# A change to a kernel

A Trainium2 kernel in raw Bass. Each change is traced through the code before it is run; then its result is given, and at the end why.

## The inputs

From the reference program:

~~~python
D_MODEL = 1024
BATCH = 1
SEQ = 256
DEPTH = 1
DEC_BATCH = 1
DEC_SEQ = 64
PAST_LEN = 128
CHUNK = 64
SSM_HEADS = 16
SSM_HEAD_DIM = 64
D_SSM = SSM_HEADS * SSM_HEAD_DIM
SSM_GROUPS = 2
D_STATE = 128
CONV_W = 4
D_CONV = D_SSM + 2 * SSM_GROUPS * D_STATE
SSD_CHUNK = CHUNK
ATT_HEADS = 8
ATT_HEAD_DIM = 64
D_ATT = ATT_HEADS * ATT_HEAD_DIM
LEFT_CHUNKS = 8
ATT_LEFT = LEFT_CHUNKS * CHUNK
BAND = ATT_LEFT + CHUNK
REL_CLIP = 128
ATT_SCALE = ATT_HEAD_DIM ** -0.5
D_MIX = D_SSM + D_ATT
D_IN_PROJ = D_SSM + D_CONV + SSM_HEADS + 3 * D_ATT
N_EXPERTS = 32
TOP_K = 4
D_FF = D_MODEL
SWIGLU_ALPHA = 1.702
SWIGLU_LIMIT = 7.0
MOE_BLOCK = 128
EPS = 1e-5
kernel_name = "hybrid_ssd_chunkattn_moe_stream_step"
_drawn_inputs = setup_inputs
def setup_inputs(seed: int = 0) -> dict:
    key = jax.random.key(seed)
    ks = jax.random.split(key, 25)
    f32 = jnp.float32
    nrm = lambda k, shape, s: jax.random.normal(k, shape, f32) * s
    att_rows = min(ATT_LEFT, PAST_LEN)
    dt0 = jnp.exp(jax.random.uniform(ks[10], (DEPTH, SSM_HEADS), f32, math.log(1e-3), math.log(1e-1)))
    return {
        'x_prompt': nrm(ks[0], (BATCH, SEQ, D_MODEL), 1.0),
        'x_sample': nrm(ks[1], (DEC_BATCH, DEC_SEQ, D_MODEL), 1.0),
        'cache_k': nrm(ks[2], (DEPTH, DEC_BATCH, att_rows, ATT_HEADS, ATT_HEAD_DIM), 1.0),
        'cache_v': nrm(ks[3], (DEPTH, DEC_BATCH, att_rows, ATT_HEADS, ATT_HEAD_DIM), 1.0),
        'state_conv': nrm(ks[4], (DEPTH, DEC_BATCH, CONV_W - 1, D_CONV), 1.0),
        'state_ssm': nrm(ks[5], (DEPTH, DEC_BATCH, SSM_HEADS, SSM_HEAD_DIM, D_STATE), 0.1),
        'norm_mix_g': 1.0 + nrm(ks[6], (DEPTH, D_MODEL), 0.02),
        'w_in': nrm(ks[7], (DEPTH, D_MODEL, D_IN_PROJ), D_MODEL ** -0.5),
        'conv_w': nrm(ks[8], (DEPTH, CONV_W, D_CONV), CONV_W ** -0.5),
        'conv_b': nrm(ks[9], (DEPTH, D_CONV), 0.02),
        'dt_bias': dt0 + jnp.log(-jnp.expm1(-dt0)),
        'a_log': jnp.log(jax.random.uniform(ks[11], (DEPTH, SSM_HEADS), f32, 1.0, 16.0)),
        'd_skip': 1.0 + nrm(ks[12], (DEPTH, SSM_HEADS), 0.1),
        'ssm_norm_g': 1.0 + nrm(ks[13], (DEPTH, D_SSM), 0.02),
        'att_norm_g': 1.0 + nrm(ks[14], (DEPTH, D_ATT), 0.02),
        'rel_bias_table': nrm(ks[15], (DEPTH, ATT_HEADS, 2 * REL_CLIP + 1), 0.1),
        'w_out': nrm(ks[16], (DEPTH, D_MIX, D_MODEL), D_MIX ** -0.5),
        'norm_ffn_g': 1.0 + nrm(ks[17], (DEPTH, D_MODEL), 0.02),
        'w_router': nrm(ks[18], (DEPTH, D_MODEL, N_EXPERTS), D_MODEL ** -0.5),
        'b_router': nrm(ks[19], (DEPTH, N_EXPERTS), 0.01),
        'w_gate_up': nrm(ks[20], (DEPTH, N_EXPERTS, D_MODEL, 2 * D_FF), D_MODEL ** -0.5),
        'b_gate_up': nrm(ks[21], (DEPTH, N_EXPERTS, 2 * D_FF), 0.02),
        'w_down': nrm(ks[22], (DEPTH, N_EXPERTS, D_FF, D_MODEL), D_FF ** -0.5),
        'b_down': nrm(ks[23], (DEPTH, N_EXPERTS, D_MODEL), 0.02),
        'norm_final_g': 1.0 + nrm(ks[24], (D_MODEL,), 0.02),
    }
def setup_inputs(seed=0):
    import zlib
    import numpy as np
    out = dict(_drawn_inputs(seed))
    spreads = {}
    factors = {'b_gate_up': 6.84, 'b_down': 7.736, 'norm_final_g': 2.837}
    for name, (base, spread) in spreads.items():
        noise = np.random.default_rng([zlib.crc32(name.encode()), seed]).standard_normal(out[name].shape)
        drawn = base * np.exp(spread * noise) if base else spread * noise
        out[name] = jnp.asarray(drawn.astype(out[name].dtype))
    for name, factor in factors.items():
        out[name] = (out[name] * factor).astype(out[name].dtype)
    return out
~~~

## The kernel

This version passes the check below. Parts that the changes do not touch are left out, as marked.

~~~python
import numpy as np
import concourse.bass as bass
from concourse import mybir
from contextlib import ExitStack
D = 1024
SP, SS = 256, 64
HEADS, P_HEAD, NSTATE, GROUPS = 16, 64, 128, 2
D_SSM = HEADS * P_HEAD
D_CONV = D_SSM + 2 * GROUPS * NSTATE
TAPS = 4
AH, AD = 8, 64
D_ATT = AH * AD
# ... lines 13 to 19 left out
NEG = -1.0e30
ROWS = [128, 128, 64]
# ... lines 22 to 24 left out
TCOL = [0, 128, 256]
TC = 320
# ... lines 27 to 30 left out
SLOTS, SLOT = 6, 4096
# ... lines 32 to 36 left out
W_IN_CHUNKS = [C_XBC, C_XBC + 512, C_XBC + 1024, C_Z, C_Z + 512, C_Q, C_Q + 512, C_Q + 1024]
N_IN, N_OUT = len(W_IN_CHUNKS), 3
# ... lines 39 to 46 left out
LANE_MIX = (9, 17)
SSD_PARTS, OUT_PARTS = 10, 16
def build(nc, x_prompt, x_sample, cache_k, cache_v, state_conv, state_ssm,
# ... lines 50 to 60 left out
    with ctx:
# ... lines 62 to 65 left out
        ring = sb("ring", [128, SLOTS, SLOT])
# ... lines 67 to 80 left out
        before = sb("before", [1, NE], i32)
# ... lines 82 to 112 left out
        mixS = late_slot[:, 0:8 * TC].rearrange("p (k n) -> p k n", n=TC)
        mixA = late_slot[:, 8 * TC:12 * TC].rearrange("p (k n) -> p k n", n=TC)
# ... lines 115 to 118 left out
        xn = view(r3, 0, NT, D)
        ot = xn[:, :, 0:D_ATT]
# ... lines 121 to 137 left out
        bias = view(r6, 0, AH, 256)
# ... lines 139 to 192 left out
        stat = sb("stat", [128, 24])
# ... lines 194 to 201 left out
        PS = ctx.enter_context(nc.psum_tensor("PS", [128, 8, 512], f32))
        table_d = nc.dram_tensor("bias_table_clipped", (AH, 383), f32)
# ... lines 204 to 215 left out
        xres_in = [sem(f"xres_in{t}") for t in range(NT)]
        w_full = [sem(f"w_full{i}") for i in range(SLOTS)]
        block = ctx.enter_context(nc.Block())
        def bank(b, rows=128):
            return PS[0:rows, b, :]
        def bc(ap, *shape):
            return ap.to_broadcast(list(shape))
        def slot_of(chunk):
            return chunk % FRONT_SLOTS
        def front_arrival(chunk):
            return 16 * (chunk // FRONT_SLOTS + 1)
# ... lines 227 to 229 left out
        def _(sp):
            def load(slot, k, src):
                sp.dma_start(ring[:, slot, :].rearrange("p (k n) -> p k n", k=k), src).then_inc(w_full[slot], 16)
            def wait_used(i):
                if i < 3:
                    sp.wait_ge(s["proj_mm"], 4 * i + 4)
                elif i < 5:
                    sp.wait_ge(s["proj_mm"], 12 + NT * (i - 2))
                elif i < N_IN:
                    sp.wait_ge(s["lane_mm"], (LANE_Q, LANE_K, LANE_V)[i - 5])
                elif i < N_IN + 2:
                    sp.wait_ge(s["out_mm"], SSD_PARTS)
                else:
                    sp.wait_ge(s["out_mm"], OUT_PARTS)
            for t in range(2):
                sp.dma_start(x[:, t, :], x_prompt[0, 128 * t:128 * t + 128, :]).then_inc(x_in[t], 16)
            sp.dma_start(x[0:SS, 2, :], x_sample[0, :, :]).then_inc(x_in[2], 16)
# ... lines 247 to 252 left out
            for j in range(N_OUT):
                wait_used(N_IN + j - FRONT_SLOTS)
                load(slot_of(N_IN + j), 4, wo[:, 4 * j:4 * j + 4, :])
            def load_expert(e, c):
# ... lines 257 to 260 left out
                rows = w[bass.ds(e, 1)].rearrange("a (h p k) n -> p (a h) k n", h=2, p=128)
                load(EXPERT_SLOT[c], k, rows[:, h, k0:k0 + k, :])
            for c in range(GU_CHUNKS + DN_CHUNKS):
# ... lines 264 to 269 stand in the diff
                first = sp.value_load(before[0:1, bass.ds(e, 1)], min_val=1, max_val=MAX_BLOCKS)
                for c in range(GU_CHUNKS + DN_CHUNKS):
                    sp.wait_ge(s[used[c]], first)
                    load_expert(e, c)
            for t in range(2):
                sp.wait_ge(s["fin_ready"], t + 1)
                sp.dma_start(y_prompt[0, 128 * t:128 * t + 128, :], xn[:, t, :]).then_inc(s["y_out"], 16)
            sp.wait_ge(s["fin_ready"], 3)
            sp.dma_start(y_sample[0, :, :], xn[0:SS, 2, :]).then_inc(s["y_out"], 16)
            sp.wait_ge(s["y_out"], 48)
            sp.wait_ge(s["ktv_out"], 6 * 16)
            sp.wait_ge(s["cso_out"], 2 * 16)
            sp.wait_ge(s["sout_out"], 2 * 16)
        @block.gpsimd
        def _(pool):
            g = nc.gpsimd
            npc = [0]
            def step(ins):
                npc[0] += 1
                ins.then_inc(s["pchain"], 1)
                pool.wait_ge(s["pchain"], npc[0])
# ... lines 291 to 308 left out
            g.memset(stat[:, :], 1.0).then_inc(s["consts"], 1)
# ... lines 310 to 314 left out
            late(brt[:, :], b_router[0:1, :].to_broadcast([128, NE]))
            pool.dma_start(s_raw, state_ssm[0, 0].rearrange("(c a) p n -> (a p) c n", a=2)).then_inc(s["sraw_in"], 16)
# ... lines 317 to 322 stand in the diff
                else:
                    pool.wait_ge(s["hst_ev"], 2)
                pool.dma_start(dst[0, 0].rearrange("(c a) p n -> (a p) c n", a=2), s_out[n]).then_inc(s["sout_out"], 16)
            def residual(t):
                pool.wait_ge(s["sqrt2"], t + 1)
                if t < 2:
                    pool.wait_ge(s["lane_mm"], LANE_MIX[t])
                else:
                    pool.wait_ge(s["turn_mm"], 1)
                src = x_prompt[0, 128 * t:128 * t + 128, :] if t < 2 else x_sample[0, :, :]
                pool.dma_start(x[0:ROWS[t], t, :], src).then_inc(xres_in[t], 16)
            def bias_rows(m, arrived):
                for part in PART_ROWS:
                    pool.dma_start(b_gu[part:part + NE, m, :], b_gate_up[0][:, D * m:D * m + D]).then_inc(arrived, 16)
# ... lines 337 to 340 left out
            pool.wait_ge(s["lane_ev"], LANES)
# ... lines 342 to 366 left out
            for t in (1, 2):
# ... lines 368 to 370 left out
                g.tensor_tensor(xrest[:, cols], xn[:, t, cols], xb[t][:, 0, cols], ALU.subtract).then_inc(s["rest_ready"], 1)
# ... lines 372 to 378 left out
        def _(act):
            a = nc.scalar
            ac_n = [0]
            def step(ins):
                ac_n[0] += 1
                ins.then_inc(s["achain"], 1)
                act.wait_ge(s["achain"], ac_n[0])
# ... lines 386 to 397 left out
            for t in range(NT):
# ... lines 399 to 401 left out
                a.activation(stat[0:rows, 3 + t:4 + t], stat[0:rows, t:t + 1], ACT.Sqrt,
                             scale=1.0 / D, bias=stat[0:rows, 10:11]).then_inc(s["ssq"], 1)
# ... lines 404 to 408 left out
            act.wait_ge(s["ext_out"], 1)
            act.dma_start(table_d.ap(), ext[:, :]).then_inc(s["ext_out"], 16)
            act.wait_ge(s["ext_out"], 17)
# ... lines 412 to 428 left out
            a.activation(dtt[:, :, :], dtt[:, :, :], ACT.Ln, bias=1.0).then_inc(s["ln_done"], 1)
# ... lines 430 to 439 left out
            def feature_out(c):
                a.activation(qk[:, c, :], PS[:, lane(), 0:HC], ACT.Copy).then_inc(s["lane_ev"], 1)
            def values_out(t):
                copy_rows(vt, t, slice(0, 512), lane()).then_inc(s["lane_ev"], 1)
            def keys_out(t):
                a.activation(kt[0:ROWS[t], t, :], PS[0:ROWS[t], lane(), :], ACT.Copy).then_inc(s["lane_ev"], 1)
            def mixed(t, k, b, at):
                return a.activation(mixS[:, k, TCOL[t]:TCOL[t] + ROWS[t]], PS[:, b, at:at + ROWS[t]], ACT.Identity,
                                    scale=gout[:, k:k + 1])
            def mixed_out(t, q):
# ... lines 450 to 452 left out
                last.then_inc(s["lane_ev"], 1)
            def state_rows(n, q, b):
                return a.activation(s_out[n][:, 4 * q:4 * q + 4, :], bank(b).rearrange("p (k n) -> p k n", k=4), ACT.Copy)
            def decays(t):
# ... lines 457 to 459 left out
                a.activation(edec[:, t, 32:48], PS[:, 0, 32:48], ACT.Exp).then_inc(s["ed_ready"], 1)
            def segments_exp(i):
                rows = ROWS[i // 2]
                act.wait_ge(s["seg_mm"], i + 1)
                if i > 1:
                    act.wait_ge(s["y_mm"], i - 1)
                a.activation(ee2[i % 2][0:rows, :, 0:rows], seg_ps(PS, rows), ACT.Exp).then_inc(s["seg_exp"], 1)
            def norm_ssd(t):
                rows = ROWS[t]
                ss = stat[0:rows, 12 + 3 * t:14 + 3 * t]
                act.wait_ge(s["y_ev"], 2 * t + 2)
                for q in range(2):
                    step(a.activation(sq[0:rows], z[0:rows, t, 512 * q:512 * q + 512], ACT.Square, accum_out=ss[:, q:q + 1]))
                a.activation(ss, ss, ACT.Sqrt, scale=1.0 / 512, bias=stat[0:rows, 10:11]).then_inc(s["sqrt2"], 1)
            def norm_att(t):
                rows = ROWS[t]
                ss = stat[0:rows, 14 + 3 * t:15 + 3 * t]
                act.wait_ge(s["o_ready"], 2 * t + 2)
                step(a.activation(sq[0:rows], ot[0:rows, t, :], ACT.Square, accum_out=ss))
                a.activation(ss, ss, ACT.Sqrt, scale=1.0 / 512, bias=stat[0:rows, 10:11]).then_inc(s["sqrt5"], 1)
            def attended_out(t):
# ... lines 481 to 487 stand in the diff
                t, rows = i // 2, ROWS[i // 2]
                nk = (128, 256, PAST + SS)[t]
                act.wait_ge(s["mx_ready"], i + 1)
                for h in range(4):
                    last = a.activation(sc[0:rows, h, 0:nk], sc[0:rows, h, 0:nk], ACT.Exp,
                                        bias=mx[0:rows, h:h + 1], accum_out=sm[0:rows, h:h + 1])
# ... lines 494 to 508 left out
            act.wait_ge(s["cso_out"], 2 * 16)
# ... lines 510 to 515 left out
            values_out(1)
            segments_exp(5)
# ... lines 518 to 549 stand in the diff
            a.activation(b_gu3[:, D:2 * D], b_gu[:, 1, :], ACT.Copy).then_inc(s["b_hi"], 1)
            norm_att(0)
            exponents(3)
            act.wait_ge(s["sout_out"], 16)
# ... lines 554 to 561 stand in the diff
                act.wait_ge(s["out_ev"], (12, 14, OUT_PARTS)[t])
                step(a.activation(squares[0:rows], x[0:rows, t, :], ACT.Square, accum_out=stat[0:rows, t:t + 1]))
                a.activation(stat[0:rows, 3 + t:4 + t], stat[0:rows, t:t + 1], ACT.Sqrt,
                             scale=1.0 / D, bias=stat[0:rows, 10:11]).then_inc(s["sqrt3"], 1)
            def high_parts(t):
                act.wait_ge(s["xn_ready"], t + 1)
                a.activation(xb[t][:, 0, :], xn[:, t, :], ACT.Copy).then_inc(s["hi_ready"], 1)
# ... lines 569 to 571 left out
            def normalised_rows(t):
                rows = ROWS[t]
                act.wait_ge(s["rstd_ready"], t)
                a.activation(xn[0:rows, t, :], x[0:rows, t, :], ACT.Identity, scale=stat[0:rows, 6 + t:7 + t])\
                    .then_inc(s["xn_ready"], 1)
            def half_turned(t):
                rows = ROWS[t]
                act.wait_ge(s["hf_mm"], 2 * t + 2)
# ... lines 580 to 587 stand in the diff
            half_turned(1)
            normalised_rows(1)
# ... lines 590 to 600 left out
            a.activation(xe, bank(3), ACT.Copy).then_inc(s["xe_ev"], 1)
# ... lines 602 to 605 left out
            with act.Fori(0, total) as b:
                act.wait_ge(s["g_ready"], b + 1)
                a.activation(sg, ug, ACT.Sigmoid, scale=ALPHA).then_inc(s["sig_ready"], 1)
# ... lines 609 to 612 left out
                a.activation(xe, bank(3), ACT.Copy).then_inc(s["xe_ev"], 1)
                act.wait_ge(s["at_mm"], b + 1)
                a.activation(at.rearrange("p a b c -> p (a b c)"), bank(4), ACT.Copy).then_inc(s["at_ev"], 1)
                act.wait_ge(s["d_mm"], b + 1)
                a.activation(yy2[:, 0, :], bank(2), ACT.Copy).then_inc(s["yy_ready"], 1)
            for t in range(NT):
# ... lines 619 to 621 left out
                a.activation(stat[0:ROWS[t], 3 + t:4 + t], stat[0:ROWS[t], t:t + 1], ACT.Sqrt,
                             scale=1.0 / D, bias=stat[0:ROWS[t], 10:11]).then_inc(s["sqrt4"], 1)
        @block.vector
        def _(dve):
            v = nc.vector
            vc = [0]
            def step(ins):
                vc[0] += 1
                ins.then_inc(s["vchain"], 1)
                dve.wait_ge(s["vchain"], vc[0])
            dve.wait_ge(s["consts"], 1)
            v.memset(stat[:, 10:11], EPS).then_inc(s["eps_ready"], 1)
# ... lines 634 to 654 left out
            v.tensor_copy(ext[:, 256:383], bc(tab[:, 2 * CLIP:NREL], AH, 127)).then_inc(s["ext_out"], 1)
# ... lines 656 to 672 left out
            v.tensor_copy(ckT[:, :, :], bank(7).rearrange("p (k n) -> p k n", k=4)).then_inc(s["ck_ready"], 1)
            for q in range(2):
                dve.wait_ge(s["sraw_mm"], q + 1)
                v.tensor_copy(hst_s[:, 512 * q:512 * q + 512], bank(5 + q)).then_inc(s["sraw_ev"], 1)
# ... lines 677 to 704 left out
            def segments(i):
                t, gg, rows = i // 2, i % 2, ROWS[i // 2]
# ... lines 707 to 709 left out
            def operands(i):
                t, gg, rows = i // 2, i % 2, ROWS[i // 2]
                hs = slice(8 * gg, 8 * gg + 8)
                xdt, xw, ee = xdt2[i % 2], xw2[i % 2], ee2[i % 2]
                if gg == 0:
                    dve.wait_ge(s["ed_ready"], t + 1)
# ... lines 716 to 718 left out
                    ins.then_inc(s["gm_ready"], 1)
                    dve.wait_ge(s["gm_ready"], t + 1)
                step(v.tensor_tensor(xdt[0:rows], xh(i), bc(dt[0:rows, t, hs].unsqueeze(2), rows, 8, P_HEAD), ALU.mult))
                v.tensor_tensor(xw[0:rows], xdt[0:rows],
                                bc(edec[0:rows, t, 16 + 8 * gg:24 + 8 * gg].unsqueeze(2), rows, 8, P_HEAD), ALU.mult)\
                    .then_inc(s["xw_ready"], 1)
                if i < 5:
                    dve.wait_ge(s["seg_mm"], i + 1)
                    segments(i + 1)
                dve.wait_ge(s["seg_exp"], i + 1)
# ... lines 729 to 734 stand in the diff
                v.tensor_copy(cso[0:6, 512 * i:512 * i + 512], PS[0:6, 5 + i, :]).then_inc(s["cso_ready"], 1)
            operands(0)
            for i in range(6):
                t, gg, rows = i // 2, i % 2, ROWS[i // 2]
                hs = slice(8 * gg, 8 * gg + 8)
                if i < 5:
# ... lines 741 to 746 stand in the diff
                hh = (hst, hst_s)[t // 2][:, 512 * gg:512 * gg + 512].rearrange("p (h d) -> p h d", d=P_HEAD)
                step(v.tensor_tensor(acc[0:rows], acc[0:rows], heads(4, rows), ALU.add))
                if t:
                    step(v.tensor_tensor(yo[0:rows], heads(5, rows),
                                         bc(edec[0:rows, t, 8 * gg:8 * gg + 8].unsqueeze(2), rows, 8, P_HEAD), ALU.mult))
                    step(v.tensor_tensor(hh, hh, bc(edec[:, t, 32 + 8 * gg:40 + 8 * gg].unsqueeze(2), 128, 8, P_HEAD), ALU.mult))
                    v.tensor_tensor(hh, hh, heads(6, 128), ALU.add).then_inc(s["yb_free"], 1)
# ... lines 754 to 758 left out
                v.tensor_tensor(zh, acc[0:rows], zh, ALU.mult).then_inc(s["y_ev"], 1)
                if i in (3, 5):
                    u = (i - 3) // 2
# ... lines 762 to 768 stand in the diff
                nk, b0 = ((128, 128), (256, 0), (PAST + SS, 0))[t]
                dve.wait_ge(s["qk_mm"], i + 1)
                if i:
                    dve.wait_ge(s["pT_mm"], i)
                step(v.scalar_tensor_tensor(
                    sc[0:rows, :, 0:nk],
                    PS[0:rows, 2 * (i % 2):2 * (i % 2) + 2, :].rearrange("p b (h n) -> p (b h) n", h=2)[:, :, 0:nk],
                    float(AD) ** -0.5, backwards(bias[0:rows, 4 * hg:4 * hg + 4, :], 255 - b0, nk), ALU.mult, ALU.add))
                if i:
                    sums_turned(i - 1)
                v.tensor_reduce(mx[0:rows, :], sc[0:rows, :, 0:nk], axis=X, op=ALU.max, negate=True)\
                    .then_inc(s["mx_ready"], 1)
            def sums_turned(i):
                if i:
                    dve.wait_ge(s["o_ready"], i)
                step(v.reciprocal(rs[:, :], sm[:, :]))
            def attended(i):
                t, hg, rows = i // 2, i % 2, ROWS[i // 2]
                dve.wait_ge(s["pv_mm"], i + 1)
                v.tensor_tensor(ot[0:rows, t, 256 * hg:256 * hg + 256].rearrange("p (h b d) -> p b h d", b=2, d=AD),
                                PS[0:rows, 6, 0:256].rearrange("p (b h d) -> p b h d", b=2, d=AD),
                                bc(rs[0:rows, :].rearrange("p (b h) -> p b h", b=2).unsqueeze(3), rows, 2, 2, AD),
                                ALU.mult).then_inc(s["o_ready"], 1)
            def weights_turned(i):
                rows, nt = ROWS[i // 2], 8 if i > 1 else 4
                dve.wait_ge(s["pT_mm"], i + 1)
# ... lines 795 to 859 stand in the diff
            dve.wait_ge(s["sqrt5"], 2)
            step(v.reciprocal(stat[:, 17:18], stat[:, 17:18]))
# ... lines 862 to 868 stand in the diff
                return v.reciprocal(stat[0:rows, 6 + t:7 + t], stat[0:rows, 3 + t:4 + t])
            def normalised_rows(t):
                rows = ROWS[t]
                v.tensor_scalar(xn[0:rows, t, :], x[0:rows, t, :], stat[0:rows, 6 + t:7 + t], None, ALU.mult)\
                    .then_inc(s["xn_ready"], 1)
            def rest(t, cols):
                dve.wait_ge(s["hi_ready"], t + 1)
                dve.wait_ge(s["xb_ready"], t)
                v.tensor_tensor(xrest[:, cols], xn[:, t, cols], xb[t][:, 0, cols], ALU.subtract).then_inc(s["rest_ready"], 1)
# ... lines 878 to 880 left out
            def turned(t):
                rows = ROWS[t]
                for h in range(2 if t == 2 else 1):
                    dve.wait_ge(s["hf_mm"], 2 * t + h + 1)
                    last = v.tensor_copy(hfT[t][:, 4 * h:4 * h + 4, :],
                                         PS[:, hf_banks(t)[h], :].rearrange("p (k n) -> p k n", k=4)[:, :, 0:rows])
                last.then_inc(s["hf_dve"], 1)
            def partial_logits(t):
                dve.wait_ge(s["lgp_mm"], t + 1)
                v.tensor_copy(lgp[t], PS[:, lgt_bank(t), 0:ROWS[t]]).then_inc(s["pl_ready"], 1)
# ... lines 891 to 896 left out
            def top_four(t):
# ... lines 898 to 902 left out
                v.tensor_reduce(chosen[0:rows, t, :], eq[0:rows, t, :, :].rearrange("p k e -> p e k"), axis=X, op=ALU.add)\
                    .then_inc(s["chosen_ready"], 1)
# ... lines 905 to 916 stand in the diff
            rest(0, slice(0, D))
            add_att(3)
# ... lines 919 to 921 left out
            partial_logits(0)
            add_att(4)
# ... lines 924 to 936 left out
            v.tensor_tensor(chosen01, chosen[:, 0, :], chosen[:, 1, :], ALU.add).then_inc(s["chosen01_ready"], 1)
# ... lines 938 to 955 left out
            def selector(e):
                v.tensor_copy(sel[:, :], bc(row_of[:, bass.ds(e, 1)], 128, CAP)).then_inc(s["sel_ready"], 1)
            def gathered(b):
                dve.wait_ge(s["xt_mm"], b + 1)
                v.tensor_tensor(xt, bank(3).rearrange("p (c h n) -> p c h n", c=4, h=2),
                                bc(gffn4[:, :, :].rearrange("p h c -> p c h").unsqueeze(3), 128, 4, 2, CAP),
                                ALU.mult).then_inc(s["xt_ev"], 1)
            def accumulate(n, t):
                rows = ROWS[t]
                for h in range(2):
                    dve.wait_ge(s["comb_mm"], n + 2 * t + h + 1)
                    xx = x[0:rows, t, 512 * h:512 * h + 512]
# ... lines 968 to 989 left out
            v.tensor_tensor(gates4, bc(expo[:, :, :].unsqueeze(2), 128, NT, 4, NE),
                            bc(ps4[:, :].unsqueeze(2).unsqueeze(3), 128, NT, 4, NE), ALU.mult).then_inc(s["gates_ready"], 1)
# ... lines 992 to 1006 left out
            with dve.Fori(0, total) as b:
# ... lines 1008 to 1018 left out
                v.tensor_scalar(ug, bank(0), LIMIT, None, ALU.min).then_inc(s["g_ready"], 1)
                dve.wait_ge(s["sig_ready"], b + 1)
                v.tensor_tensor(sg, sg, ug, ALU.mult).then_inc(s["glu_ready"], 1)
# ... lines 1022 to 1045 left out
        def _(pe):
            mm = nc.tensor.matmul
            def tr(out, in_):
                k = in_.shape[0]
                return nc.tensor.transpose(out, in_, ident[0:k, 0:k])
# ... lines 1051 to 1082 left out
            def rows_by(b, t, lhs, rhs, first, end):
                if t < 2:
                    return mm(PS[:, b, :], lhs, rhs, start=first, stop=end)
                for q in range(2):
                    last = mm(PS[64 * q:64 * q + 64, b, 0:256], lhs, rhs[:, 256 * q:256 * q + 256],
                              start=first, stop=end)
                return last
# ... lines 1090 to 1151 left out
            def lane():
                if g[0] >= 2:
                    pe.wait_ge(s["lane_ev"], g[0] - 1)
# ... lines 1155 to 1177 left out
            def sums(t):
                rows, hc = ROWS[t], slice(HCOL[t], HCOL[t] + ROWS[t])
                if t:
                    pe.wait_ge(s["ed_ready"], t)
                    pe.wait_ge(s["gm_ready"], t)
# ... lines 1183 to 1189 left out
            def segment_sums(i):
# ... lines 1191 to 1199 left out
                last.then_inc(s["seg_mm"], 1)
            def chunk_outputs(i):
                t, gg, rows = i // 2, i % 2, ROWS[i // 2]
                hc = slice(HCOL[t], HCOL[t] + rows)
                state = (hst, hst_s)[t // 2]
                pe.wait_ge(s["xw_ready"], i + 1)
                pe.wait_ge(s["m_ready"], i + 1)
                if i:
                    pe.wait_ge(s["yb_free"], i)
                xdt, xw, ee = xdt2[i % 2], xw2[i % 2], ee2[i % 2]
                for h in range(8):
                    mm(PS[0:rows, 4, 64 * h:64 * h + 64], ee[0:rows, h, 0:rows], xdt[0:rows, h, :], start=True, stop=True)
                if t:
# ... lines 1213 to 1218 stand in the diff
            pe.wait_ge(s["proj_ev"], CT + 2 * NT)
            segment_sums(0)
# ... lines 1221 to 1223 left out
            chunk_outputs(0)
# ... lines 1225 to 1239 left out
            chunk_outputs(3)
# ... lines 1241 to 1243 left out
            state_lane(0)
            state_lane(1)
# ... lines 1246 to 1254 stand in the diff
                if i >= 2:
                    pe.wait_ge(s["mx_ready"], i - 1)
                for h in range(4):
                    head = head_of(hg, h)
                    par = slice(64 * (head % 2), 64 * (head % 2) + 64)
                    q_ = qk[par, head // 2, HCOL[t]:HCOL[t] + rows]
                    o = PS[0:rows, 2 * (i % 2) + h // 2, :]
                    at0 = 256 * (h % 2)
                    if t < 2:
                        nk = 128 * (t + 1)
                        last = mm(o[:, at0:at0 + nk], q_, qk[par, 4 + head // 2, 0:nk], start=True, stop=True)
                    else:
                        mm(o[:, at0:at0 + PAST], q_, ckT[par, head // 2, :], start=True, stop=True)
                        last = mm(o[:, at0 + PAST:at0 + PAST + SS], q_,
                                  qk[par, 4 + head // 2, HCOL[2]:HCOL[2] + SS], start=True, stop=True)
                last.then_inc(s["qk_mm"], 1)
# ... lines 1271 to 1282 left out
            def weigh_values(i):
                t, hg, rows = i // 2, i % 2, ROWS[i // 2]
                pe.wait_ge(s["pT_ready"], i + 1)
                if i:
                    pe.wait_ge(s["o_ready"], i)
                keys = KEYS[t]
                for h in range(4):
                    head = head_of(hg, h)
                    for kk, nk in enumerate(keys):
                        c = len(keys) * h + kk
                        if t == 2:
                            vals = (cv[:, :], vt[0:SS, 2, :])[kk]
                        else:
                            vals = vt[:, kk, :]
# ... lines 1297 to 1333 stand in the diff
                for c in range(4):
                    lhs, rhs = mixA[:, c, TCOL[t]:TCOL[t] + ROWS[t]], w[:, c, 512 * h:512 * h + 512]
                    if t < 2:
                        last = mm(bank(b), lhs, rhs, start=(c == 0), stop=(c == 3))
                    else:
                        for q in range(2):
                            last = mm(PS[64 * q:64 * q + 64, b, 0:256], lhs, rhs[:, 256 * q:256 * q + 256],
                                      start=(c == 0), stop=(c == 3))
                last.then_inc(s["out_mm"], 1)
            def turn_rows(t):
                rows = ROWS[t]
                pe.wait_ge(s["out_ev"], (12, 14, OUT_PARTS)[t])
                for h in range(2):
                    for c in range(4):
                        last = tr(PS[:, hf_banks(t)[h], 128 * c:128 * c + rows],
                                  x[0:rows, t, 512 * h + 128 * c:512 * h + 128 * c + 128])
                    last.then_inc(s["hf_mm"], 1)
            def partial_logits(t):
                pe.wait_ge(s["hf_dve"], t + 1)
                if t < 2:
                    pe.wait_ge(s["hf_act"], t + 1)
                for j in range(2):
                    for q in range(4):
                        last = mm(PS[32 * q:32 * q + NE, lgt_bank(t), 0:ROWS[t]], wr[:, 2 * q + j, :], hfT[t][:, 2 * q + j, :],
                                  start=(j == 0), stop=(j == 1))
                last.then_inc(s["lgp_mm"], 1)
            def logits(t):
# ... lines 1361 to 1422 stand in the diff
            turn_rows(1)
            att_part(5)
            partial_logits(1)
# ... lines 1426 to 1428 left out
            turn_rows(2)
# ... lines 1430 to 1439 left out
            mm(PS[:, 2, 0:NE], ones[0:SS, :], chosen[0:SS, 2, :], start=False, stop=True).then_inc(s["pos_mm"], 1)
# ... lines 1441 to 1488 left out
            with pe.Fori(0, total) as b:
# ... lines 1490 to 1496 left out
                for c in range(GU_CHUNKS):
# ... lines 1498 to 1500 left out
                    pe.wait_ge(w_full[EXPERT_SLOT[c]], expert_arrival(c) + 16 * e)
# ... lines 1502 to 1532 left out
                for c in range(DN_CHUNKS):
                    i = GU_CHUNKS + c
                    pe.wait_ge(w_full[EXPERT_SLOT[i]], expert_arrival(i) + 16 * e)
# ... lines 1536 to 1544 left out
def head_of(group, n):
    return 4 * group + 2 * (n % 2) + n // 2
# ... lines 1547 to 1552 left out
def att_bank(n):
    return (7, 7, 7, 0, 7, 1)[n]
def lgt_bank(t):
# ... lines 1556 to 1561 stand in the diff
    v = PS[0:rows, 2:4, 0:4 * rows]
    return v.rearrange("p b (h n) -> p b h n", n=rows)
# ... lines 1564 to 1567 left out
_OUTS = [(1, SP, D), (1, SS, D), (1, 1, SP, AH, AD), (1, 1, SP, AH, AD), (1, 1, TAPS - 1, D_CONV),
# ... lines 1569 to 1586 left out
~~~

## The check

Each version is built for the chip and then run in the instruction-level simulator with its race detector on. The run must end, and the outputs must be finite and agree with the reference within bounds. A version can fail by a data race, a semaphore race, a deadlock, NaN or inf, wrong values, a read of memory that it has not written, or a refusal by the build. The simulator fills memory that was never written with NaN and refuses most reads of bytes that still belong to an earlier tile.

## Change 1, to the kernel above

~~~diff
--- before.py
+++ after.py
@@ -264,6 +264,14 @@
                 slot = EXPERT_SLOT[c]
                 wait_used(max(range(slot, FRONT, FRONT_SLOTS)) if slot < FRONT_SLOTS else N_IN)
                 load_expert(0, c)
+                if c == 1:
+                    sp.wait_ge(s["ext_out"], 17)
+                    sp.wait_ge(s["seg_mm"], 6)
+                    sp.wait_ge(s["y_mm"], 5)
+                    for q in range(4):
+                        sp.dma_start(bias[:, 2 * q:2 * q + 2, :], bass.AP(
+                            table_d, head_of(q // 2, 2 * (q % 2)) * 383, [[1, 128], [2 * 383, 2], [1, 256]]))\
+                            .then_inc(s["bias_in"], 16)
             sp.wait_ge(s["route_ready"], 1)
             used = ["gs_used", "gs_used1", "gs_used2", "gu_mm", "ds_used", "d_mm"]
             with sp.Fori(1, NE) as e:
@@ -317,6 +325,7 @@
             pool.wait_ge(s["cso_ready"], 3)
             pool.dma_start(conv_prompt[0, 0], cso[0:3, :]).then_inc(s["cso_out"], 16)
             pool.dma_start(conv_sample[0, 0], cso[3:6, :]).then_inc(s["cso_out"], 16)
+            step(g.memset(xn[64:128, 2, :], 0.0))
             def state_out(n, dst):
                 if n == 0:
                     pool.wait_ge(s["lane_ev"], LANE_STATE)
@@ -481,7 +490,7 @@
                 rows = ROWS[t]
                 act.wait_ge(s["att_mm"], t + 1)
                 for c in range(4):
-                    last = a.activation(mixA[:, c, TCOL[t]:TCOL[t] + rows], PS[:, 7, 128 * c:128 * c + rows],
+                    last = a.activation(mixA[:, c, TCOL[t]:TCOL[t] + rows], PS[:, att_turn_bank(t), 128 * c:128 * c + rows],
                                         ACT.Identity, scale=gout[:, 8 + c:9 + c])
                 last.then_inc(s["mixA_ready"], 1)
             def exponents(i):
@@ -518,32 +527,28 @@
             values_out(2)
             for q in range(2):
                 state_rows(0, q, lane()).then_inc(s["lane_ev"], 1)
-            act.wait_ge(s["y_mm"], 5)
-            for q in range(4):
-                act.dma_start(bias[:, 2 * q:2 * q + 2, :], bass.AP(
-                    table_d, head_of(q // 2, 2 * (q % 2)) * 383, [[1, 128], [2 * 383, 2], [1, 256]]))\
-                    .then_inc(s["bias_in"], 16)
-            norm_ssd(1)
             mixed_out(1, 0)
             mixed_out(1, 1)
+            norm_ssd(1)
             for t in range(NT):
                 keys_out(t)
+            norm_ssd(2)
             for q in range(2):
                 act.wait_ge(s["hst_mm"], q + 1)
                 state_rows(1, q, 4 + q).then_inc(s["hst_ev"], 1)
             exponents(0)
-            norm_ssd(2)
             act.wait_ge(s["rec2"], 1)
             for q in range(2):
                 a.activation(z[0:SS, 2, 512 * q:512 * q + 512], z[0:SS, 2, 512 * q:512 * q + 512], ACT.Identity,
                              scale=stat[0:SS, 18 + q:19 + q]).then_inc(s["mixn"], 1)
             exponents(1)
+            act.wait_ge(s["cso_out"], 2 * 16)
+            act.wait_ge(s["turn_mm"], 1)
+            for k in range(8):
+                last = mixed(2, k, 6, 64 * k)
+            last.then_inc(s["mixS_ready"], 1)
             act.wait_ge(s["rows_in"], 3 * 16)
             a.activation(b_gu3[:, 0:D], b_gu[:, 0, :], ACT.Copy).then_inc(s["b_hi"], 1)
-            act.wait_ge(s["turn_mm"], 1)
-            for k in range(8):
-                last = mixed(2, k, 7, 64 * k)
-            last.then_inc(s["mixS_ready"], 1)
             exponents(2)
             act.wait_ge(s["up_in"], 7 * 16)
             a.activation(yy2[:, 0, :], b_dn, ACT.Copy).then_inc(s["b_hi"], 1)
@@ -554,8 +559,8 @@
             attended_out(0)
             exponents(4)
             norm_att(1)
+            attended_out(1)
             exponents(5)
-            attended_out(1)
             act.wait_ge(s["ktv_out"], 6 * 16)
             def mean_square(t):
                 rows = ROWS[t]
@@ -580,8 +585,8 @@
                 a.activation(hfT[t][:, 4:8, :], PS[:, hf_banks(t)[1], :].rearrange("p (k n) -> p k n", k=4)[:, :, 0:rows],
                              ACT.Copy).then_inc(s["hf_act"], 1)
             mean_square(0)
+            half_turned(0)
             norm_att(2)
-            half_turned(0)
             high_parts(0)
             middle_parts(0)
             mean_square(1)
@@ -729,6 +734,32 @@
                 v.tensor_tensor(ee[0:rows, :, 0:rows], ee[0:rows, :, 0:rows],
                                 bc(gm[0:rows, gg, 0:rows].unsqueeze(1), rows, 8, rows), ALU.mult)\
                     .then_inc(s["m_ready"], 1)
+            def add_ssd(n):
+                t, h, gg = (n // 4, n // 2 % 2, n % 2) if n < 8 else (2, n - 8, 0)
+                if n % 4 == 0:
+                    dve.wait_ge(xres_in[t], 16)
+                dve.wait_ge(s["out_mm"], n + 1)
+                if n:
+                    dve.wait_ge(s["out_ev"], n)
+                add_part(t, h, ssd_bank(n), stat[:, 12 + 3 * t + gg:13 + 3 * t + gg] if t < 2 else None)
+            def add_att(n):
+                t, h = n // 2, n % 2
+                dve.wait_ge(s["out_mm"], SSD_PARTS + n + 1)
+                dve.wait_ge(s["out_ev"], SSD_PARTS + n)
+                add_part(t, h, att_bank(n), stat[:, 14 + 3 * t:15 + 3 * t])
+            def add_part(t, h, b, scale):
+                if t < 2:
+                    xx = x[:, t, 512 * h:512 * h + 512]
+                    last = v.scalar_tensor_tensor(xx, bank(b), scale, xx, ALU.mult, ALU.add)
+                else:
+                    for q in range(2):
+                        xx = x[0:SS, 2, 512 * h + 256 * q:512 * h + 256 * q + 256]
+                        part = PS[64 * q:64 * q + SS, b, 0:256]
+                        if scale is None:
+                            last = v.tensor_tensor(xx, xx, part, ALU.add)
+                        else:
+                            last = v.scalar_tensor_tensor(xx, part, scale[64 * q:64 * q + SS], xx, ALU.mult, ALU.add)
+                last.then_inc(s["out_ev"], 1)
             segments(0)
             for i in range(3):
                 dve.wait_ge(s["cst_mm"], i + 1)
@@ -741,6 +772,11 @@
                     operands(i + 1)
                 if i:
                     dve.wait_ge(s["y_ev"], i)
+                if i == 5:
+                    add_ssd(0)
+                    dve.wait_ge(s["bias_in"], 64)
+                    step(v.memset(bias[0:64, :, 0:64], NEG))
+                    add_ssd(1)
                 step(v.tensor_tensor(acc[0:rows], xh(i), bc(dsk[0:rows, hs].unsqueeze(2), rows, 8, P_HEAD), ALU.mult))
                 dve.wait_ge(s["y_mm"], i + 1)
                 zh = z[0:rows, t, 512 * gg:512 * gg + 512].rearrange("p (h d) -> p h d", d=P_HEAD)
@@ -762,7 +798,6 @@
                     dve.wait_ge(s["sqrt2"], u + 1)
                     ss = stat[0:ROWS[u], 12 + 3 * u:14 + 3 * u]
                     step(v.reciprocal(ss, ss))
-            step(v.memset(xn[64:128, 2, :], 0.0))
             step(v.memset(chosen[64:128, 2, :], 0.0))
             def softmax(i):
                 t, hg, rows = i // 2, i % 2, ROWS[i // 2]
@@ -795,65 +830,35 @@
                 v.tensor_copy(pT[:, 0:nt, 0:rows],
                               PS[:, 4:6, :].rearrange("p b (h n) -> p (b h) n", h=4)[:, 0:nt, 0:rows])\
                     .then_inc(s["pT_ready"], 1)
-            def add_ssd(n):
-                t, h, gg = (n // 4, n // 2 % 2, n % 2) if n < 8 else (2, n - 8, 0)
-                if n % 4 == 0:
-                    dve.wait_ge(xres_in[t], 16)
-                dve.wait_ge(s["out_mm"], n + 1)
-                if n:
-                    dve.wait_ge(s["out_ev"], n)
-                add_part(t, h, 7, stat[:, 12 + 3 * t + gg:13 + 3 * t + gg] if t < 2 else None)
-            def add_att(n):
-                t, h = n // 2, n % 2
-                dve.wait_ge(s["out_mm"], SSD_PARTS + n + 1)
-                dve.wait_ge(s["out_ev"], SSD_PARTS + n)
-                add_part(t, h, att_bank(n), stat[:, 14 + 3 * t:15 + 3 * t])
-            def add_part(t, h, b, scale):
-                if t < 2:
-                    xx = x[:, t, 512 * h:512 * h + 512]
-                    last = v.scalar_tensor_tensor(xx, bank(b), scale, xx, ALU.mult, ALU.add)
-                else:
-                    for q in range(2):
-                        xx = x[0:SS, 2, 512 * h + 256 * q:512 * h + 256 * q + 256]
-                        part = PS[64 * q:64 * q + SS, b, 0:256]
-                        if scale is None:
-                            last = v.tensor_tensor(xx, xx, part, ALU.add)
-                        else:
-                            last = v.scalar_tensor_tensor(xx, part, scale[64 * q:64 * q + SS], xx, ALU.mult, ALU.add)
-                last.then_inc(s["out_ev"], 1)
-            dve.wait_ge(s["bias_in"], 64)
-            step(v.memset(bias[0:64, :, 0:64], NEG))
             softmax(0)
-            add_ssd(0)
-            add_ssd(1)
             add_ssd(2)
-            weights_turned(0)
-            softmax(1)
             dve.wait_ge(s["sqrt2"], 3)
             v.reciprocal(stat[0:SS, 18:20], stat[0:SS, 18:20]).then_inc(s["rec2"], 1)
             add_ssd(3)
+            weights_turned(0)
+            softmax(1)
+            add_ssd(4)
             attended(0)
-            add_ssd(4)
+            add_ssd(5)
             weights_turned(1)
             softmax(2)
-            add_ssd(5)
+            add_ssd(6)
             attended(1)
-            add_ssd(6)
+            add_ssd(7)
             weights_turned(2)
             softmax(3)
-            add_ssd(7)
+            add_ssd(8)
             attended(2)
-            add_ssd(8)
+            add_ssd(9)
             weights_turned(3)
             softmax(4)
             dve.wait_ge(s["sqrt5"], 1)
             step(v.reciprocal(stat[:, 14:15], stat[:, 14:15]))
-            add_ssd(9)
+            add_att(0)
             attended(3)
-            add_att(0)
+            add_att(1)
             weights_turned(4)
             softmax(5)
-            add_att(1)
             attended(4)
             dve.wait_ge(s["b_hi"], 2)
             step(v.tensor_tensor(yy2[:, 1, :], b_dn, yy2[:, 0, :].bitcast(f32), ALU.subtract))
@@ -862,7 +867,6 @@
             weights_turned(5)
             sums_turned(5)
             add_att(2)
-            attended(5)
             def rstd(t):
                 rows = ROWS[t]
                 dve.wait_ge(s["sqrt3"], t + 1)
@@ -905,12 +909,13 @@
             def positions(t0, t1, found):
                 step(v.tensor_tensor(pg[:, :, t0:t1].rearrange("p e t -> p t e"), found.rearrange("p (t e) -> p t e", e=NE),
                                      chosen[:, t0:t1, :], ALU.mult))
+            turned(0)
+            attended(5)
             dve.wait_ge(s["att_mm"], 3)
             v.tensor_tensor(mixA[:, :, TCOL[2]:TC], PS[:, 1, :].rearrange("p (k n) -> p k n", n=128)[:, :, 0:SS],
                             bc(gout[:, 8:12].unsqueeze(2), 128, 4, SS), ALU.mult).then_inc(s["mixA_ready"], 1)
             step(rstd(0))
             normalised_rows(0)
-            turned(0)
             dve.wait_ge(s["sqrt5"], 3)
             step(v.reciprocal(stat[SS:128, 20:21], stat[0:SS, 20:21]))
             step(v.reciprocal(stat[0:SS, 20:21], stat[0:SS, 20:21]))
@@ -1213,6 +1218,29 @@
                     mm(PS[0:rows, 5, :], conv[:, XT + 2 + gg, hc], state[:, 512 * gg:512 * gg + 512], start=True, stop=True)
                 mm(PS[:, 6, :], bt[0:rows, t, 128 * gg:128 * gg + 128], xw[0:rows].rearrange("p h d -> p (h d)"),
                    start=True, stop=True).then_inc(s["y_mm"], 1)
+            def w_out_rows(j):
+                return ring[:, slot_of(N_IN + j), :].rearrange("p (k n) -> p k n", k=4)
+            def ssd_part(n):
+                t, h, gg = (n // 4, n // 2 % 2, n % 2) if n < 8 else (2, n - 8, 0)
+                if n % 4 == 0:
+                    if t < 2:
+                        pe.wait_ge(s["lane_ev"], LANE_MIX[t])
+                    else:
+                        pe.wait_ge(s["mixS_ready"], 1)
+                if n == 0:
+                    pe.wait_ge(s["gm_ready"], 3)
+                    pe.wait_ge(s["ed_ready"], 3)
+                if n < 2:
+                    pe.wait_ge(w_full[slot_of(N_IN + n)], front_arrival(N_IN + n))
+                if n:
+                    pe.wait_ge(s["out_ev"], n)
+                groups = (gg,) if t < 2 else (0, 1)
+                for j in groups:
+                    for c in range(4):
+                        last = rows_by(ssd_bank(n), t, mixS[:, 4 * j + c, TCOL[t]:TCOL[t] + ROWS[t]],
+                                       w_out_rows(j)[:, c, 512 * h:512 * h + 512],
+                                       j == groups[0] and c == 0, j == groups[-1] and c == 3)
+                last.then_inc(s["out_mm"], 1)
             pe.wait_ge(s["cso_ready"], 3)
             wq, wk, wv = chunk(5), None, None
             feature_lane(wq, 0)
@@ -1246,9 +1274,11 @@
             chunk_outputs(4)
             mixed_lane(1, 0)
             mixed_lane(1, 1)
+            ssd_part(0)
             key_lane(0)
+            ssd_part(1)
+            chunk_outputs(5)
             key_lane(1)
-            chunk_outputs(5)
             key_lane(2)
             def scores(i):
                 t, hg, rows = i // 2, i % 2, ROWS[i // 2]
@@ -1297,37 +1327,19 @@
                         last = mm(PS[0:rows, 6, 64 * h:64 * h + 64], pT[0:nk, c, 0:rows],
                                   vals[:, 64 * head:64 * head + 64], start=(kk == 0), stop=(kk == len(keys) - 1))
                 last.then_inc(s["pv_mm"], 1)
-            def w_out_rows(j):
-                return ring[:, slot_of(N_IN + j), :].rearrange("p (k n) -> p k n", k=4)
-            def ssd_part(n):
-                t, h, gg = (n // 4, n // 2 % 2, n % 2) if n < 8 else (2, n - 8, 0)
-                if n % 4 == 0:
-                    if t < 2:
-                        pe.wait_ge(s["lane_ev"], LANE_MIX[t])
-                    else:
-                        pe.wait_ge(s["mixS_ready"], 1)
-                if n < 2:
-                    pe.wait_ge(w_full[slot_of(N_IN + n)], front_arrival(N_IN + n))
-                if n:
-                    pe.wait_ge(s["out_ev"], n)
-                groups = (gg,) if t < 2 else (0, 1)
-                for j in groups:
-                    for c in range(4):
-                        last = rows_by(7, t, mixS[:, 4 * j + c, TCOL[t]:TCOL[t] + ROWS[t]],
-                                       w_out_rows(j)[:, c, 512 * h:512 * h + 512],
-                                       j == groups[0] and c == 0, j == groups[-1] and c == 3)
-                last.then_inc(s["out_mm"], 1)
             def turn_attended(t):
                 rows = ROWS[t]
-                pe.wait_ge(s["o_ready"], 2 * t + 2)
+                pe.wait_ge(s["o_ready"], (3, 4, 6)[t])
                 for c in range(4):
-                    last = tr(PS[:, (7, 7, 1)[t], 128 * c:128 * c + rows], ot[0:rows, t, 128 * c:128 * c + 128])
+                    last = tr(PS[:, att_turn_bank(t), 128 * c:128 * c + rows], ot[0:rows, t, 128 * c:128 * c + 128])
                 last.then_inc(s["att_mm"], 1)
             def att_part(n):
                 t, h = n // 2, n % 2
                 b = att_bank(n)
                 if h == 0:
                     pe.wait_ge(s["mixA_ready"], t + 1)
+                if n < 3:
+                    pe.wait_ge(s["out_ev"], SSD_PARTS + n)
                 if n == 0:
                     pe.wait_ge(w_full[slot_of(N_IN + 2)], front_arrival(N_IN + 2))
                 w = w_out_rows(2)
@@ -1361,62 +1373,55 @@
                 pe.wait_ge(s["pl_ready"], t + 1)
                 mm(PS[0:ROWS[t], lgt_bank(t), 256:256 + NE], lgp[t], stack[:, :], start=True, stop=True).then_inc(s["lgt_mm"], 1)
             pe.wait_ge(s["lane_ev"], LANES)
+            pe.wait_ge(s["out_ev"], 2)
             scores(0)
-            ssd_part(0)
+            ssd_part(2)
             pe.wait_ge(s["yb_free"], 6)
             for q in range(2):
                 for c in range(4):
                     last = tr(PS[:, 4 + q, 128 * c:128 * c + 128], hst_s[:, 512 * q + 128 * c:512 * q + 128 * c + 128])
                 last.then_inc(s["hst_mm"], 1)
-            ssd_part(1)
             pe.wait_ge(s["seg_exp"], 6)
             scores(1)
-            ssd_part(2)
+            ssd_part(3)
             pe.wait_ge(s["hst_ev"], 2)
             turn_weights(0)
-            ssd_part(3)
+            ssd_part(4)
             weigh_values(0)
             scores(2)
-            ssd_part(4)
+            ssd_part(5)
             turn_weights(1)
-            ssd_part(5)
+            pe.wait_ge(s["mixn"], 2)
+            pe.wait_ge(s["o_ready"], 1)
+            for k in range(8):
+                last = tr(PS[:, 6, 64 * k:64 * k + 64], z[0:SS, 2, 128 * k:128 * k + 128])
+            last.then_inc(s["turn_mm"], 1)
+            ssd_part(6)
+            pe.wait_ge(s["mixS_ready"], 1)
             weigh_values(1)
-            pe.wait_ge(s["mixn"], 2)
-            pe.wait_ge(s["out_ev"], 6)
-            for k in range(8):
-                last = tr(PS[:, 7, 64 * k:64 * k + 64], z[0:SS, 2, 128 * k:128 * k + 128])
-            last.then_inc(s["turn_mm"], 1)
             scores(3)
-            pe.wait_ge(s["mixS_ready"], 1)
-            ssd_part(6)
+            ssd_part(7)
             turn_weights(2)
-            ssd_part(7)
+            ssd_part(8)
             weigh_values(2)
-            pe.wait_ge(s["out_ev"], 8)
+            scores(4)
             turn_attended(0)
-            scores(4)
-            pe.wait_ge(s["mixA_ready"], 1)
-            ssd_part(8)
+            ssd_part(9)
             turn_weights(3)
-            ssd_part(9)
+            att_part(0)
             weigh_values(3)
             scores(5)
-            pe.wait_ge(s["out_ev"], 10)
-            att_part(0)
+            att_part(1)
             turn_weights(4)
-            pe.wait_ge(s["out_ev"], 11)
-            att_part(1)
+            turn_attended(1)
             weigh_values(4)
-            pe.wait_ge(s["out_ev"], 12)
-            turn_attended(1)
+            att_part(2)
             turn_weights(5)
-            att_part(2)
+            turn_rows(0)
             weigh_values(5)
-            pe.wait_ge(s["mx_ready"], 6)
-            turn_rows(0)
+            partial_logits(0)
             turn_attended(2)
             att_part(3)
-            partial_logits(0)
             pe.wait_ge(s["out_ev"], 13)
             att_part(4)
             logits(0)
@@ -1556,6 +1561,10 @@
     return (4, 0, 7)[t]
 def out_banks(t):
     return ((6, 7), (2, 4), (6, 7))[t]
+def ssd_bank(n):
+    return 0 if n < 2 else 7
+def att_turn_bank(t):
+    return (6, 1, 1)[t]
 def hf_banks(t):
     return ((2, 3), (5, 6), (2, 3))[t]
 def seg_ps(PS, rows):
~~~

### Trace

1. The hunks, in order.
- SP: after expert load `c == 1`, waits on `ext_out` 17, `seg_mm` 6 and `y_mm` 5, then four bias DMAs.
- Pool: memset of `xn[64:128, 2]` after the `cso` DMAs.
- ACT: `attended_out` reads `att_turn_bank(t)`. The bias DMAs leave, `norm_ssd` moves, `mixed(2)` reads bank 6 and comes before the `b_gu3` copy, `attended_out(1)` precedes `exponents(5)`, and `half_turned(0)` precedes `norm_att(2)`.
- DVE: the add helpers move up, `add_ssd(0)`, the bias memset and `add_ssd(1)` go to `i == 5`, later adds shift by about one place, and `turned(0)` precedes `attended(5)`.
- PE: `ssd_part(0/1)` go among the key lanes in bank 0, the order of the rest shifts, and some waits leave.
- Helpers: `ssd_bank` is 0 or 7, `att_turn_bank` is (6, 1, 1).

2. Bias on SP. Is the table complete? `ext_out` gets 1 from DVE and 16 from ACT's DMA, so 17 needs both. The old ACT point had passed `seg_mm >= 6` in `segments_exp(5)` and then `y_mm >= 5`; SP names both. `y_mm` 5 follows `m_ready` 5, which follows `seg_exp` 5, so ACT's writes of `ee2[0]` are covered too. Nothing printed shows another tenant of `r6` that only ACT's program order protected.

3. Can the new SP place deadlock? DVE at `i == 5` waits `bias_in` 64. SP must first pass `wait_used` for c = 0 and 1. `EXPERT_SLOT` and `FRONT_SLOTS` are left out. If those slots last held chunks 6 and 7, as five front slots would allow, the waits are `LANE_K` and `LANE_V`; a slot needing `out_mm` 10 would hang. For the lane case, PE must reach `chunk_outputs(4)` for `y_mm` 5; can it then go on to `key_lane(2)` with DVE standing at `bias_in`? `ssd_part(1)` needs `out_ev` 1, given by `add_ssd(0)` before that wait. `chunk_outputs(5)` needs `xw_ready` 6 and `m_ready` 6 from `operands(5)`, issued at i = 4, and `yb_free` 5. ACT's `keys_out` loop comes before `norm_ssd(2)`, whose `y_ev` 6 would otherwise block it. `norm_ssd(1)` needs only `y_ev` 4. The lane case makes progress.

4. `add_ssd(0)` inputs. `xres_in[0]` comes from `residual(0)`, needing `sqrt2` 1 and `lane_mm`; the Pool call's place is left out. The scale `stat[:, 12:13]` is inverted at i = 3 in the u = 0 branch. `ssd_part(0)` reads `mixS` after `lane_ev` 9 and `w_full` of chunk 8; `ssd_part(1)` waits for chunk 9. SP issues both of those before any expert load.

5. Bank 0. `decays` reads bank 0, and `ssd_part(0)` waits `ed_ready` 3 and `gm_ready` 3. `ssd_part(1)` waits `out_ev` 1. `scores(0)` writes banks 0 and 1 after `lane_ev` LANES and `out_ev` 2. Whether a key lane uses bank 0 is in the omitted body of `lane()`; no printed line shows it. `ssd_part(2)` goes to bank 7 only after all lanes are evacuated.

6. Bank 6. `weigh_values(0)` writes it and `attended(0)` reads it. The turn of z waits `o_ready` 1 and fills 8 x 64 = 512 columns, exactly one bank. ACT copies it out, then `mixS_ready` 1 is awaited before `weigh_values(1)`. `turn_attended(0)` waits `o_ready` 3, so `attended(2)` has read. Before `weigh_values(3)` stands `att_part(0)`, whose `mixA_ready` 1 wait covers ACT's read. No conflict.

7. Bank 1. `turn_attended(1)` waits `o_ready` 4 and writes where `scores(4)` was. Did `softmax(4)` finish reading? `turn_weights(4)` consumes exponentials, and `exponents(4)` waits `mx_ready` 5; the wait inside `turn_weights` is left out, but its data needs it. `turn_attended(2)` follows `att_part(2)`, which waited `mixA_ready` 2. Banks 2 and 3 for `turn_rows(0)` are the same question with the removed `mx_ready` 6: `turn_weights(5)` lies before it and `exponents(5)` waits exactly 6.

8. Bank 7. Each `ssd_part(n)` waits `out_ev` n. `att_part` 0, 1, 2 wait 10, 11, 12, and `att_part(4)` waits 13 after `add_att(2)`. `att_part(3)` takes bank 0, already free.

9. Middle trip by hand. DVE: `add_ssd(6)`, `attended(1)`, `add_ssd(7)`, `weights_turned(2)`, `softmax(3)`, `add_ssd(8)`, `attended(2)`. PE: `ssd_part(6)` (`out_ev` 6), `mixS_ready`, `weigh_values(1)`, `scores(3)`, `ssd_part(7)` (7), `turn_weights(2)`, `ssd_part(8)` (8), `weigh_values(2)`. Each add's part precedes it and each wait names an earlier add. `add_ssd(8)` needs `xres_in[2]`, whose `residual(2)` needs `turn_mm` 1, already given. ACT's `rows_in` wait now follows `mixS_ready`, which only releases PE sooner.

10. Reused SBUF. `pT` is overwritten by `weights_turned(i)`; `attended(i-1)`, which waits `pv_mm` i, precedes it for i = 1 to 5. `rs`: `sums_turned(5)` waits `o_ready` 5, and `attended(5)` comes after it. `stat[:, 14]` is inverted before `add_att(0)`, column 17 before `add_att(2)`.

11. The tail. PE: `turn_weights(5)`, `turn_rows(0)` (`out_ev` 12), `weigh_values(5)`, `partial_logits(0)`, `turn_attended(2)`. The logits wait `hf_dve` 1 and `hf_act` 1. DVE's `turned(0)` needs only `hf_mm` 1 and precedes `attended(5)`; ACT's `half_turned(0)` now precedes `norm_att(2)`, which needs `o_ready` 6. Both moves are required and both are present. Bank 4 was read by `weights_turned(5)`, and `weigh_values(5)` waited `pT_ready` 6. `normalised_rows(0)` overwrites `ot` only after `att_mm` 3.

12. `hfT[0]` is now written while `weigh_values(5)` may still read `pT` and `vt`. Its allocation is left out, so an overlap is neither shown nor excluded.

13. Pool memset. It touches partitions 64 to 127 of tile 2; `attended` writes rows 0:64 there, so nothing overwrites the zeros early. Does a reader see it? `step` waits `pchain`, and later Pool DMAs raise `sout_out` and `xres_in`, awaited by ACT and DVE before `high_parts(2)`. Pool writing SBUF is legal. Whether r3 holds a live SSD buffer at `cso_ready` 3 is decided in the omitted allocation lines.

14. Weighing. Every printed bank and semaphore chain closes, and the removed waits have replacements. What remains sits in omitted lines: the slot order behind `c == 1`, the tenants of r3 and `hfT`, and the lane banks. The riskiest new access is the early write of bank 0 by `ssd_part(0)`, closed for `decays` by `pe.wait_ge(s["ed_ready"], 3)`. The forecast is a pass, with an aliasing race as the chief alternative.

Verdict before the run: it passes the check (chance of passing: 75 in 100).

### Result

The version passed the check. It also gave the right result on a Trainium2 chip.

## Why change 1 passed

A near version deadlocked:

~~~text
DeadlockException: Deadlock detected!
simulate(): machine quiescent with 23 timeline(s) still parked — deadlock:
  core 0 I-1103: parked on SemWait { wait: SyncWait { sync_type: semaphore, id: 165, ant_name: Some("att_mm"), wait_mode: sem_ge_imm, wait_value: Some(3), wait_reg: None }, receive_overhead_ns: 7 }
  core 0 I-2317: parked on SemWait { wait: SyncWait { sync_type: semaphore, id: 173, ant_name: Some("hf_dve"), wait_mode: sem_ge_imm, wait_value: Some(1), wait_reg: None }, receive_overhead_ns: 12 }
[cut]
~~~

From that version to this one:

~~~diff
--- before.py
+++ after.py
@@ -586,6 +586,6 @@
                              ACT.Copy).then_inc(s["hf_act"], 1)
             mean_square(0)
+            half_turned(0)
             norm_att(2)
-            half_turned(0)
             high_parts(0)
             middle_parts(0)
@@ -868,5 +868,4 @@
             sums_turned(5)
             add_att(2)
-            attended(5)
             def rstd(t):
                 rows = ROWS[t]
@@ -911,4 +910,6 @@
                 step(v.tensor_tensor(pg[:, :, t0:t1].rearrange("p e t -> p t e"), found.rearrange("p (t e) -> p t e", e=NE),
                                      chosen[:, t0:t1, :], ALU.mult))
+            turned(0)
+            attended(5)
             dve.wait_ge(s["att_mm"], 3)
             v.tensor_tensor(mixA[:, :, TCOL[2]:TC], PS[:, 1, :].rearrange("p (k n) -> p k n", n=128)[:, :, 0:SS],
@@ -916,5 +917,4 @@
             step(rstd(0))
             normalised_rows(0)
-            turned(0)
             dve.wait_ge(s["sqrt5"], 3)
             step(v.reciprocal(stat[SS:128, 20:21], stat[0:SS, 20:21]))
~~~

The delicate place is the end of the attention phase. PE runs `partial_logits(0)` and only then `turn_attended(2)`. The first waits `pe.wait_ge(s["hf_dve"], t + 1)`, value 1; the second gives the third `att_mm`. DVE must therefore give `hf_dve` before `dve.wait_ge(s["att_mm"], 3)`. `turned(0)`, now printed above that wait, does so, and needs only `hf_mm` 1 from `turn_rows(0)`, already issued on PE.

In the near version `turned(0)` stood below the wait, after `normalised_rows(0)`. The message shows one timeline parked on `att_mm` 3 (I-1103) and one on `hf_dve` 1 (I-2317). These are likely DVE and PE, as the code has those waits there. Each is ahead of the increment the other needs. The rule comes from the code and the message: each engine's waits are passed in its program order.

The original kernel had the same DVE order, but PE ran `turn_attended(2)` before `partial_logits(0)`, so `att_mm` 3 came first.

ACT's order was not the blocker. `norm_att(2)` waits `o_ready` 6, given by `attended(5)`, which needs `weigh_values(5)`; PE issues that before `partial_logits(0)`. A version with only the `turned(0)` move was not run. The chip run gave the right result.

The trace in hindsight. The forecast was right. Step 11 decided it by following `turned(0)`, `hf_dve` 1 and `partial_logits(0)`. Its words "Both moves are required" are false: only the DVE move is, because `o_ready` 6 depends on `weigh_values(5)`, which precedes `partial_logits(0)` on PE, so `norm_att(2)` before `half_turned(0)` still ends. The trace also never tied `turned(0)` to the `att_mm` 3 wait as a cycle. Steps 3, 5, 12 and 13 rested on left-out lines: the expert slots behind `c == 1`, the lane banks, the place of `hfT`, and the tenants of r3. The passing run settles the hang doubt of step 3 and shows that the simulator found no race on the others.

To carry over. When one engine's consumer is moved ahead of another increment it gives, check that the engine feeding the consumer produces its input before waiting for that increment.
